# A change to a kernel

A Trainium2 kernel in Tile. Each change is traced through the code before it is run; then its result is given, and at the end why.

## The inputs

From the reference program:

~~~python
D_MODEL = 1024
BATCH = 1
SEQ = 512
DEPTH = 1
CHUNK = 64
EPS = 1e-6
RWKV_HEAD = 64
RWKV_HEADS = 8
RWKV_WIDTH = RWKV_HEADS * RWKV_HEAD
DECAY_LORA = 64
ICLR_LORA = 64
GATE_LORA = 128
GN_EPS = 64e-5
MLSTM_HEADS = 4
MLSTM_DK = 64
MLSTM_DV = 128
MLSTM_QK = MLSTM_HEADS * MLSTM_DK
MLSTM_WIDTH = MLSTM_HEADS * MLSTM_DV
CONV_WIDTH = 4
GATE_SOFTCAP = 15.0
MIX_WIDTH = RWKV_WIDTH + MLSTM_WIDTH
RWKV_COLS = 3 * RWKV_WIDTH + DECAY_LORA + ICLR_LORA + GATE_LORA
MLSTM_COLS = 2 * MLSTM_QK + 2 * MLSTM_WIDTH + 2 * MLSTM_HEADS
IN_COLS = RWKV_COLS + MLSTM_COLS
N_GROUPS = 4
EXPERTS_PER_GROUP = 8
N_EXPERTS = N_GROUPS * EXPERTS_PER_GROUP
TOP_K = 2
D_EXPERT = 256
D_CONV = D_MODEL
CONV_WIDTH_2 = 31
SSM_EXPAND = 2
D_INNER = SSM_EXPAND * D_MODEL
HEAD_DIM = 64
N_SSM_HEADS = D_INNER // HEAD_DIM
D_STATE = 128
SSM_CONV_WIDTH = 4
D_XBC = D_INNER + 2 * N_GROUPS * D_STATE
D_FF = ((8 * D_MODEL // 3 + 255) // 256) * 256
NORM_EPS = 1e-6
LN_EPS = 1e-5
def setup_inputs(seed=0):
    out = dict(first_inputs(seed))
    for name, value in second_inputs(seed + 1).items():
        if name != "x":
            out[name + "_2"] = value
    return out
def setup_inputs(seed=0):
    import zlib
    import numpy as np
    out = dict(_drawn_inputs(seed))
    spreads = {}
    factors = {'ada_b': 4.462,
     'mix_norm_w': 7.935,
     'rwkv_w_up': 22.04,
     'rwkv_k_k': 200.0,
     'rwkv_k_a': 4.494,
     'rwkv_gn_w': 64.0,
     'rwkv_gn_b': 200.0,
     'mlstm_conv_b': 200.0,
     'mlstm_i_b': 64.0,
     'mlstm_hn_w': 64.0,
     'ffn_norm_w': 31.816,
     'moe_b_group': 64.0,
     'moe_b_router': 64.0,
     'b_ada_mix_2': 5.571,
     'conv_dw_b_2': 8.0,
     'conv_ln_w_2': 3.976,
     'conv_ln_b_2': 35.732,
     'ssm_conv_b_2': 8.0,
     'd_skip_2': 8.0,
     'ssm_norm_w_2': 3.068,
     'b_ada_ffn_2': 4.781,
     'rwkv_w0': 8.0,
     'mlstm_conv_w': 8.0,
     'mlstm_f_b': 8.0}
    for name, (base, spread) in spreads.items():
        noise = np.random.default_rng([zlib.crc32(name.encode()), seed]).standard_normal(out[name].shape)
        drawn = base * np.exp(spread * noise) if base else spread * noise
        out[name] = __import__('jax').numpy.asarray(drawn.astype(out[name].dtype))
    for name, factor in factors.items():
        out[name] = (out[name] * factor).astype(out[name].dtype)
    return out
~~~

## The kernel

This version passes the check below. Parts that the changes do not touch are left out, as marked.

~~~python
import math
from contextlib import ExitStack, contextmanager
import concourse.bass as bass
import concourse.tile as tile
from concourse import mybir
from concourse._compat import with_exitstack
F32 = mybir.dt.float32
F32R = mybir.dt.float32r
I32 = mybir.dt.int32
AF = mybir.ActivationFunctionType
ALU = mybir.AluOpType
AX = mybir.AxisListType
PSUM = bass.MemoryType.PSUM
DRAM = bass.MemoryType.DRAM
# ... lines 15 to 17 left out
class Kern:
    def __init__(self, ctx, tc, a):
        self.ctx, self.tc, self.nc, self.a = ctx, tc, tc.nc, a
        self.pc = self.pg = ctx.enter_context(tc.tile_pool(name="const", bufs=1))
        self.pw = ctx.enter_context(tc.tile_pool(name="weights", bufs=1))
        self.pb = None
        self.nb = {}
        self.ps = ctx.enter_context(tc.tile_pool(name="psum", bufs=1, space=PSUM))
        self.pd = ctx.enter_context(tc.tile_pool(name="dram", bufs=1, space=DRAM))
        self.cols, self.rows = {}, {}
# ... lines 28 to 32 left out
    def stage(self, name, **nb):
        with self.tc.tile_pool(name=name, bufs=1, reuse_waits="tile") as pool:
            self.pb = self.pc = pool
            self.nb = nb
            yield
    LATER = (600, 0)
    @contextmanager
    def right(self, name):
        with self.tc.tile_pool(name=name, bufs=1, side="right", reuse_waits="tile") as pool:
# ... lines 42 to 62 left out
    def u(self, shape=(128, 512), dt=F32, name="u"):
        return self.pb.tile(list(shape), dt, name=name, tag="u2", bufs=self.nb["u2"])
    def v4(self, shape, dt=F32, name="v"):
        return self.pb.tile(list(shape), dt, name=name, tag="v4", bufs=self.nb["v4"])
    def half(self, shape, dt=F32, name="half"):
        return self.pr.tile(list(shape), dt, name=name, tag="h8", bufs=1)
    def r(self, shape, dt=F32, name="r", bufs=1):
        return self.pb.tile(list(shape), dt, name=name, tag="r_" + name, bufs=bufs)
    def big(self, shape=(128, 8, 512), dt=F32, name="big"):
        return self.pg.tile(list(shape), dt, name=name, tag="big", bufs=2)
    def keep(self, shape, dt=F32, name="keep"):
        self.uid += 1
        return self.pg.tile(list(shape), dt, name="%s_%d" % (name, self.uid))
    def mm(self, shape=(128, 512), name="mm"):
        return self.ps.tile(list(shape), F32, name=name, tag="mm", bufs=3)
    def pt(self, shape=(128, 512), name="pt"):
        return self.ps.tile(list(shape), F32, name=name, tag="pt", bufs=5)
# ... lines 80 to 84 left out
    def fetch(self, d):
        t = self.u(name="fetch")
        self.nc.gpsimd.dma_start(t, d)
        return t
    def consts(self):
        nc, pc = self.nc, self.pc
# ... lines 91 to 93 left out
        self.ident = pc.tile([128, 128], F32, name="ident")
        g.affine_select(self.ident, self.ones, pattern=[[1, 128]], base=0, channel_multiplier=-1,
                        compare_op=ALU.is_equal, fill=0.0)
        self.eps = pc.tile([128, 1], F32, name="eps")
        g.memset(self.eps, 1e-6)
        self.mhalf = pc.tile([128, 16], F32, name="mhalf")
# ... lines 100 to 102 left out
        cur, at, groups = None, 0, []
# ... lines 104 to 116 left out
        for t, rows, parts in groups:
# ... lines 118 to 133 left out
            get = lambda t, dt: self.pw.tile([128, 1024], dt, name=t, tag=t, bufs=3 if t == "wraw" else 2)
# ... lines 135 to 156 left out
        raw = self.pw.tile([128, 1024], F32, name="wraw", tag="wraw", bufs=3)
# ... lines 158 to 178 left out
        V = nc.vector
# ... lines 180 to 191 left out
    def ada_cols(self, cs, w, n0, bias, name, scale_by=None):
# ... lines 193 to 199 left out
        nc.vector.tensor_tensor(c, p, bias, op=ALU.add)
# ... lines 201 to 203 left out
    def ada_now(self, cs, w, n0, bias, name, k0, kn, scale_by=None):
        nc = self.nc
        Te = nc.tensor
# ... lines 207 to 221 left out
        pc = self.pt([128, kn], name="adap")
# ... lines 223 to 247 left out
        self.rows[name] = dst
        yield
    def row(self, name):
        r = self.v4([128, 1024], name="row")
        self.nc.gpsimd.dma_start(r, self.rows[name].to_broadcast([128, 1024]))
        return r
    def rstd(self, xs):
        nc = self.nc
        st = self.pb.tile([128, 4], F32, name="rstd", tag="stat", bufs=8)
        for j in range(2):
            junk = self.u(name="junk")
            nc.scalar.activation(junk, xs[j], AF.Square, accum_out=st[:, j:j + 1])
        nc.vector.tensor_tensor(st[:, 2:3], st[:, 0:1], st[:, 1:2], op=ALU.add)
        nc.vector.tensor_scalar(st[:, 2:3], st[:, 2:3], 1.0 / 1024, 1e-6, op0=ALU.mult, op1=ALU.add)
        nc.gpsimd.tensor_tensor(st[:, 3:4], st[:, 2:3], self.mhalf[:, 0:1], op=ALU.pow)
        return st[:, 3:4]
    def to_features(self, xs):
        out = []
        for k in range(NK):
            p = self.pt(name="xtp")
            for t in range(NT):
                self.nc.tensor.transpose(p[:, t * 128:(t + 1) * 128],
                                         xs[t][k // 4][:, (k % 4) * 128:(k % 4 + 1) * 128], self.ident)
# ... lines 271 to 273 left out
            else:
                self.nc.scalar.activation(h, p, AF.Copy)
            out.append(h)
        return out
    def modulate(self, xT, R, scale, shift, keep=False):
        hi, lo = self.big(dt=F32R, name="hhi"), self.big(dt=F32R, name="hlo")
        self.modulate_part(hi, lo, range(NK), xT, R, scale, shift, keep)
        return hi, lo
    def modulate_part(self, hi, lo, ks, xT, R, scale, shift, keep=False):
        nc = self.nc
        for k in ks:
            src, s, b = xT[k], scale[:, k:k + 1], shift[:, k:k + 1]
            x = self.u(name="xm") if keep else src
            nc.vector.scalar_tensor_tensor(x, src, s, R, op0=ALU.mult, op1=ALU.mult)
            nc.scalar.activation(hi[:, k], x, AF.Identity, bias=b)
            nc.vector.scalar_tensor_tensor(lo[:, k], x, b, hi[:, k].bitcast(F32), op0=ALU.add, op1=ALU.subtract)
    def spread(self, col4):
        p = self.pt(name="spread")
        for t in range(NT):
            self.nc.tensor.matmul(p[:, t * 128:(t + 1) * 128], col4[:, t:t + 1].to_broadcast([128, 128]), self.ident,
                                  start=True, stop=True)
        return p
    def residual(self, xsrc, w, y, gate, dst=None, nk=NK, features=True, dstT=None, logits=None, mul=None, back=False,
                 each=None):
        nc = self.nc
        Te = nc.tensor
# ... lines 300 to 302 left out
        for j in range(4):
            c0 = j * 256
            ps = [self.mm([128, 2, 256], name="pres") for _ in range(2)]
            ks = list(range(0, nk, 4))
            for n, k0 in enumerate(reversed(ks) if back else ks):
                kn = min(4, nk - k0)
                hi, lo = self.wblock(w, c0, 256, k0, kn)
                for t in range(NT):
                    s = slice(t * 128, (t + 1) * 128)
                    for k in range(kn):
                        xh, xl = y[0][k0 + k][:, s], y[1][k0 + k][:, s]
                        first = n == 0 and k == 0 and t % 2 == 0
                        last = n == len(ks) - 1 and k == kn - 1
                        o = ps[t // 2][:, t % 2]
                        Te.matmul(o, xh, hi[:, k], start=first, stop=False, skip_group_check=True)
                        Te.matmul(o, xl, hi[:, k], start=False, stop=False, skip_group_check=True)
                        Te.matmul(o, xh, lo[:, k], start=False, stop=last, skip_group_check=True)
                self.pump(2)
                if each is not None:
# ... lines 322 to 324 left out
            for i in range(2):
# ... lines 326 to 328 left out
                nc.vector.tensor_tensor(y_, ps[i], g, op=ALU.mult)
                nc.vector.tensor_tensor(x, x, y_, op=ALU.add)
                for t in range(2):
                    nc.scalar.activation(y_[:, t], x[:, t], AF.Square, accum_out=ss[:, j, 2 * i + t:2 * i + t + 1])
                if dst is not None:
# ... lines 334 to 336 left out
            for k in range(2 * j, 2 * j + 2):
# ... lines 338 to 340 left out
                for t in range(NT):
                    Te.transpose(p[:, t * 128:(t + 1) * 128],
                                 row[t // 2][:, t % 2, (k % 2) * 128:(k % 2 + 1) * 128], self.ident)
# ... lines 344 to 346 left out
                else:
                    nc.scalar.activation(h, p, AF.Copy)
                xT.append(h)
                if dstT is not None:
                    nc.gpsimd.dma_start(dstT[k], h)
                if logits is not None:
# ... lines 353 to 356 left out
            if mul is not None and j < 3:
# ... lines 358 to 361 left out
        nc.gpsimd.tensor_tensor(ss[:, 5], ss[:, 4], self.mhalf[:, 0:4], op=ALU.pow)
        return pieces, ss[:, 5], xT
    def log1pexp(self, out, z, sign):
        V, A = self.nc.vector, self.nc.scalar
        sh = [128, z.shape[1], z.shape[2]]
        t = lambda nm: self.pb.tile(sh, F32, name=nm, tag=nm, bufs=1)
        e, w, w2, p = t("lp_e"), t("lp_w"), t("lp_w2"), t("lp_p")
        A.activation(e, z, AF.Abs)
        A.activation(e, e, AF.Exp, scale=-1.0)
        V.tensor_scalar(w, e, 2.0, None, op0=ALU.add)
        V.reciprocal(w, w)
        V.tensor_tensor(w, w, e, op=ALU.mult)
        V.tensor_tensor(w2, w, w, op=ALU.mult)
        cs = [2.0 / (2 * k + 1) for k in range(9)]
        V.tensor_scalar(p, w2, cs[8], cs[7], op0=ALU.mult, op1=ALU.add)
# ... lines 377 to 379 left out
        V.tensor_tensor(p, p, w, op=ALU.mult)
        if sign > 0:
            V.scalar_tensor_tensor(out, z, 0.0, p, op0=ALU.max, op1=ALU.add)
        else:
            V.scalar_tensor_tensor(out, z, 0.0, p, op0=ALU.min, op1=ALU.subtract)
# ... lines 385 to 387 left out
    return ap.rearrange("o j (r c) -> (o j r) c", c=128)
class RWKV:
    HEADS = (slice(0, 64), slice(64, 128))
    PACE = 1
    def __init__(self, K, h, w_in):
        self.K, self.h, self.w = K, h, w_in
        nc, pc = K.nc, K.pr
        g = nc.gpsimd
        P = lambda n, w=128: pc.tile([128, w], F32, name=n)
        self.strict, self.incl = P("rw_strict", 64), P("rw_incl", 64)
        for m, op in ((self.strict, ALU.is_gt), (self.incl, ALU.is_ge)):
            g.memset(m, 1.0)
            for q in self.HEADS:
                g.affine_select(m[q], m[q], pattern=[[1, 64]], base=0, channel_multiplier=-1, compare_op=op, fill=0.0)
        self.mhead = P("rw_head")
        g.memset(self.mhead, 0.0)
        for q in self.HEADS:
            g.memset(self.mhead[q, q.start:q.stop], 1.0)
        self.mlow = P("rw_low", 64)
# ... lines 407 to 414 stand in the diff
        self.om = P("rw_om", 14)
        nc.vector.tensor_scalar(self.om, K.cols["mu"], -1.0, 1.0, op0=ALU.mult, op1=ALU.add)
        self.oka = P("rw_oka", 4)
        nc.vector.tensor_scalar(self.oka, K.cols["k_a"], -1.0, 1.0, op0=ALU.mult, op1=ALU.add)
        self.pick8 = pc.tile([128, 4, 8], F32, name="rw_pick8")
        g.memset(self.pick8, 1.0 / 64)
        for h, q in enumerate(self.HEADS):
            g.affine_select(self.pick8[q], self.pick8[q], pattern=[[2, 4], [-1, 8]], base=h, channel_multiplier=0,
                            compare_op=ALU.is_equal, fill=0.0)
        self.l8 = P("rw_l8", 1)
        g.memset(self.l8, 8.0 * math.log(2.0))
        self.pcs = pc.tile([128, 4, 8], F32, name="rw_pc")
        self.lora = [K.u(name="lora") for _ in range(2)]
        for j, n in enumerate(("rwkv_w_up", "rwkv_a_up")):
            g.memset(self.lora[j], 0.0)
            nc.sync.dma_start(self.lora[j][j * 64:j * 64 + 64], K.a[n][0])
    def shifted(self, i, name, out=None):
        K, nc = self.K, self.K.nc
        wb = K.wblock(self.w, i * 128, 128)
        p = K.mm(name="pin")
        K.proj_f(p, wb, 0, 128, self.h)
        u = K.u([128, 8, 64], name=name) if out is None else out
        p3 = p.rearrange("p (c t) -> p c t", t=64)
        mu = K.cols["mu"][:, i:i + 1]
        nc.scalar.activation(u, p3, AF.Copy, scale=self.om[:, i:i + 1])
# ... lines 440 to 443 left out
    def project(self):
        K, nc = self.K, self.K.nc
        V, A, Te = nc.vector, nc.scalar, nc.tensor
# ... lines 447 to 450 left out
        for p in range(4):
            for j, (lst, b) in enumerate(((sg, "w0"), (al, "a0"))):
                ps = K.pt(name="plora")
                Te.matmul(ps, self.lora[j][:, p * 128:(p + 1) * 128], t, start=True, stop=True)
                o = K.u(name="sg")
                A.activation(o, ps, AF.Sigmoid, bias=K.cols[b][:, p:p + 1])
# ... lines 457 to 461 left out
        for p in range(4):
            uk = flat(self.shifted(4 + p, "uk"))
            sq = K.u(name="sq")
            A.activation(sq, uk, AF.Square, scale=K.cols["k_k"][:, p:p + 1])
            ps = K.pt(name="pn2")
            Te.matmul(ps, self.mhead, sq, start=True, stop=True)
            V.tensor_scalar(sq, ps, 1e-24, None, op0=ALU.max)
            uks.append(uk)
            rns.append(sq)
        for p in range(4):
            A.activation(rns[p], rns[p], AF.Ln, scale=65536.0)
        self.q5, self.bv = [], []
        c3 = lambda x: x.rearrange("p (c t) -> p c t", t=64)
        for p in range(4):
            c1 = lambda n: K.cols[n][:, p:p + 1]
            q5 = K.pr.tile([128, 8, 5, 64], F32, name="q5", tag="q5", bufs=4)
            uk, kk = uks[p], rns[p]
            A.activation(kk, kk, AF.Exp, scale=-0.5, bias=self.l8)
# ... lines 480 to 482 left out
            Pt = K.pr.tile([128, 8, 65], F32, name="P", tag="Ppad", bufs=2)
            nc.gpsimd.memset(Pt[:, :, 0:1], 1.0)
            A.activation(Pt[:, :, 1:65], c3(L), AF.Exp, scale=-DECAY)
            iP = K.u(name="iP")
            A.activation(iP, L, AF.Exp, scale=DECAY)
# ... lines 488 to 499 left out
            pb = K.pt(name="pbon")
            Te.matmul(pb, self.mhead, k2, start=True, stop=True)
            self.shifted(8 + p, "uv", out=q5[:, :, 4])
            bv = K.u(name="bv")
            V.tensor_tensor(c3(bv), c3(pb), q5[:, :, 4], op=ALU.mult)
            self.q5.append(q5)
            self.bv.append(K.spill(bv))
    def pair(self, out, lhsT, rhs, start=True, stop=True):
        for s in self.HEADS:
            self.K.nc.tensor.matmul(out[s], lhsT[s], rhs[s], start=start, stop=stop)
    def solve(self):
        K, nc = self.K, self.K.nc
        V, A_, g = nc.vector, nc.scalar, nc.gpsimd
        self.AT = AT = K.half([128, 32, 64], name="AT")
        for p in range(4):
            for hf in range(2):
                ps = K.pt([128, 4, 64], name="pA")
                m = p * 8 + hf * 4
                for i in range(4):
                    q5 = self.q5[p][:, hf * 4 + i]
                    self.pair(ps[:, i], q5[:, 2], q5[:, 1])
                A_.activation(AT[:, m:m + 4], ps, AF.Copy)
            yield
        A = K.v4([128, 32, 32], name="Amat")
        T = self.T = K.v4([128, 32, 32], name="Tmat")
        tmp = K.v4([128, 32, 32], name="Ttmp")
# ... lines 526 to 531 left out
        for s in range(31):
# ... lines 533 to 535 left out
            V.tensor_tensor(T[:, s + 1:, :s + 1], T[:, s + 1:, :s + 1], tmp[:, :n, :s + 1], op=ALU.subtract)
            yield
    def join(self):
        K, nc = self.K, self.K.nc
        V, g = nc.vector, nc.gpsimd
        AT, T, qs = self.AT, self.T, self.qs
        DD = K.big([128, 2, 32, 64], name="DD")
        Dm, DT = DD[:, 0], DD[:, 1]
        self.TT = TT = K.big([128, 32, 128], name="TT")
        for z in (Dm, DT, TT):
            g.memset(z, 0.0)
        yield
        for q, f in qs:
            V.transpose(DT[q, :, f].rearrange("p m t -> p t m"), T[q])
            V.transpose(Dm[q, :, f].rearrange("p m t -> p t m"), T[q].rearrange("p t s -> p s t"))
            yield
        low = self.mlow[:, None, :].to_broadcast([128, 8, 64])
        for p in range(4):
            m = slice(p * 8, p * 8 + 8)
            ps = K.pt([128, 8, 64], name="pX")
            for c in range(8):
                self.pair(ps[:, c], AT[:, p * 8 + c], Dm[:, p * 8 + c])
            X = K.u([128, 8, 64], name="X")
            V.tensor_tensor(X, ps, low, op=ALU.mult)
            yield
            pT = K.pt([128, 8, 64], name="pTT")
            for c in range(8):
                self.pair(pT[:, c], X[:, c], DT[:, p * 8 + c])
            for q in self.HEADS:
                V.tensor_tensor(TT[q, m, q], DT[q, m], pT[q], op=ALU.subtract)
            yield
    def scan(self):
        K, nc = self.K, self.K.nc
        V, A, Te, g = nc.vector, nc.scalar, nc.tensor, nc.gpsimd
        tile = lambda n, w=128, b=4: K.pr.tile([128, w], F32, name=n, tag="rw_" + n, bufs=b)
        self.Y = [K.u(name="yr") for _ in range(4)]
        NX = 4
        x4s, bts = [], []
        for i in range(NX):
            x4 = K.u([128, 4, 128], name="x4")
            bt = K.pr.tile([128, 128], F32, name="rw_bt%d" % i)
            for q in self.HEADS:
# ... lines 578 to 584 left out
        def prep(n):
# ... lines 586 to 592 left out
            for i, x in enumerate((b, kx, vx)):
                Te.transpose(g1[:, i * 128:(i + 1) * 128], x, K.ident)
            s1 = tile("s1", 384, 5)
            A.activation(s1, g1, AF.Copy)
# ... lines 597 to 600 left out
            MT = tile("MT", 128, 5)
            V.tensor_tensor(MT.rearrange("p (a b) -> p a b", a=2), g2[:, 0:2],
                            self.incl[:, None, :].to_broadcast([128, 2, 64]), op=ALU.mult)
            for q in self.HEADS:
                V.tensor_tensor(BT[q, q], g2[q, 2], self.strict[q], op=ALU.mult)
            units[n] = [s1, MT, al, BT, None, None, None]
        def first(n):
            c, p = divmod(n, 4)
            s1, MT, al, BT = units[n][:4]
            q1 = K.mm([128, 512], name="pq1")
# ... lines 611 to 615 left out
            A.activation(R1, o, AF.Copy)
            units[n][4:6] = [q1, R1]
        def second(n):
# ... lines 619 to 622 left out
            SA = tile("SA")
            A.activation(SA, o, AF.Copy, scale=-1.0)
            units[n][6] = SA
        def third(n):
            c, p = divmod(n, 4)
            s1, MT, _, _, q1, _, SA = units.pop(n)
# ... lines 629 to 638 left out
            if c < 7:
                Sn = tile("St", 128, 6)
                pcc = self.pcs[:, p, c:c + 1]
                if c:
                    StP = tile("StP", 128, 3)
                    A.activation(StP, St[p], AF.Copy, scale=pcc)
# ... lines 645 to 648 left out
            V.tensor_copy(self.Y[p][:, c * 64:(c + 1) * 64], qy)
# ... lines 650 to 666 left out
        for _ in self.finish(1):
            pass
    def finish(self, half):
        K, nc = self.K, self.K.nc
        V, A, Te = nc.vector, nc.scalar, nc.tensor
        c = slice(half * 256, half * 256 + 256)
        if half == 0:
            self.gup = K.u(name="gup")
            nc.gpsimd.dma_start(self.gup, K.a["rwkv_g_up"][0])
            self.gd = K.fetch(self.gd)
            self.bv = [K.fetch(b) for b in self.bv]
            yield
        sqs = []
# ... lines 680 to 687 stand in the diff
            A.activation(sq, y, AF.Square)
            sqs.append(sq)
            yield
        pv = K.pt([8, 256], name="pvar")
        for p in range(4):
            Te.matmul(pv, self.pick8[:, p], sqs[p], start=(p == 0), stop=(p == 3))
        vr = K.u([8, 256], name="vrow")
# ... lines 695 to 697 left out
        for t in range(2):
            Te.transpose(pvt[:, t], vr[:, t * 128:(t + 1) * 128], K.ident[0:8, 0:8])
        rs = K.u([128, 2, 2, 8], name="rs")
        V.tensor_scalar(rs[:, 0], pvt, 64e-5, None, op0=ALU.add)
        nc.gpsimd.tensor_tensor(rs[:, 1].rearrange("p t h -> p (t h)"), rs[:, 0].rearrange("p t h -> p (t h)"),
                                K.mhalf, op=ALU.pow)
        wide = []
        for t in range(2):
            w = K.u([128, 8, 64], name="rsw")
            A.activation(w, rs[:, 1, t, :, None].to_broadcast([128, 8, 64]), AF.Copy)
            wide.append(w.rearrange("p h j -> p (h j)"))
        yield
        for p in range(4):
            y = self.Y[p][:, c]
            pr = K.pt([128, 2, 128], name="prs")
            for t in range(2):
                Te.matmul(pr[:, t], wide[t][:, p * 128:(p + 1) * 128], K.ident, start=True, stop=True)
            V.tensor_tensor(y, y, pr.rearrange("p t c -> p (t c)"), op=ALU.mult)
            V.tensor_scalar(y, y, K.cols["gn_w"][:, p:p + 1], K.cols["gn_b"][:, p:p + 1], op0=ALU.mult, op1=ALU.add)
            V.tensor_tensor(y, y, self.bv[p][:, c], op=ALU.add)
            pg = K.pt([128, 256], name="pgate")
            Te.matmul(pg, self.gup[:, p * 128:(p + 1) * 128], self.gd[:, c], start=True, stop=True)
            V.tensor_tensor(y, y, pg, op=ALU.mult)
            yield
class MLSTM:
# ... lines 723 to 732 stand in the diff
                        compare_op=ALU.is_ge, fill=-30000.0)
        self.gb = pc.tile([128, 8], F32, name="ml_gb")
        for j, n in enumerate(("mlstm_i_b", "mlstm_f_b")):
            nc.sync.dma_start(self.gb[:, j * 4:j * 4 + 4], K.a[n].to_broadcast([128, 4]))
    def proj(self, c0, width=128):
        K = self.K
        wb = K.wblock(self.w, 1792 + c0, width)
        p = K.mm(name="pin")
# ... lines 741 to 743 left out
    def project(self):
        K, nc = self.K, self.K.nc
        V, A, Te = nc.vector, nc.scalar, nc.tensor
# ... lines 747 to 749 left out
        gt = K.pc.tile([128, 4, 8], F32, name="gt")
        pT = K.pt([128, 4, 8], name="pgt")
        for t in range(4):
            Te.transpose(pT[:, t], gf[:, t * 128:(t + 1) * 128], K.ident[0:8, 0:8])
        V.tensor_tensor(gt, pT, self.gb[:, None, :].to_broadcast([128, 4, 8]), op=ALU.add)
        A.activation(gt, gt, AF.Tanh, scale=1.0 / 15)
        V.tensor_scalar(gt, gt, 15.0, None, op0=ALU.mult)
        K.log1pexp(gt[:, :, 4:8], gt[:, :, 4:8], sign=-1.0)
        self.gates = []
        for j in range(2):
            pj = K.pt([4, 512], name="prow")
            for t in range(4):
                Te.transpose(pj[:, t * 128:(t + 1) * 128], gt[:, t, j * 4:j * 4 + 4], K.ident)
            gj = K.u([4, 512], name="grow")
            V.tensor_copy(gj, pj)
            self.gates.append(gj)
        self.decays()
        self.qk = []
        for i in range(4):
            p = self.proj(i * 128)
            acc = K.u(name="qk")
            w = lambda j: K.cols["cw"][:, j * 4 + i:j * 4 + i + 1]
            A.activation(acc, p, AF.Identity, scale=w(3), bias=K.cols["cb"][:, i:i + 1])
            for j in range(3):
                d = 3 - j
# ... lines 775 to 781 stand in the diff
                hi, lo = K.wblock(self.w, 2304 + j * 256, 256, kh * 4, 4)
                for t in range(4):
                    s = slice(t * 128, (t + 1) * 128)
                    o = ps[t // 2][:, t % 2]
                    for k in range(4):
                        xh, xl = self.h[0][:, kh * 4 + k, s], self.h[1][:, kh * 4 + k, s]
                        Te.matmul(o, xh, hi[:, k], start=(kh == 0 and k == 0 and t % 2 == 0), stop=False,
                                  skip_group_check=True)
                        Te.matmul(o, xl, hi[:, k], start=False, stop=False, skip_group_check=True)
# ... lines 791 to 797 stand in the diff
            A.activation(o, self.proj(1024 + i * 128), AF.Sigmoid)
            self.o.append(K.spill(o))
    def decays(self):
        K, nc = self.K, self.K.nc
        V, Te = nc.vector, nc.tensor
        li, lf = self.gates
        row = lambda n: K.u([4, 512], name=n)
        m, cb, r0, r13, r2 = (row(n) for n in ("m", "cb", "R0", "R13", "R2"))
        rows = [r0, r13[:, 0:384], r2[:, 0:256], r13[:, 384:512]]
        V.tensor_tensor_scan(m, lf, li, 0.0, op0=ALU.add, op1=ALU.max)
        one = K.ones[0:4, 0:1]
        for s in range(4):
            n = 512 - 128 * s
            V.tensor_tensor_scan(rows[s], one.to_broadcast([4, n]), lf[:, s * 128:], 0.0, op0=ALU.mult, op1=ALU.add)
# ... lines 812 to 883 stand in the diff
    K.sheet([("c", vec(a["c"])), ("c2", vec(a["c_2"])), ("ada_b", vec(a["ada_b"])), ("nw", vec(a["mix_norm_w"]))], K.pg, nc.sync)
    cs, cs2 = K.silu_c("c"), K.silu_c("c2")
    K.cs2 = cs2
    ada_w, ada_b = a["ada_w"][0], K.cols["ada_b"]
    part = lambda j: ada_b[:, j * 8:(j + 1) * 8]
    xs = []
    for t in range(NT):
        xs.append([K.u(name="x") for _ in range(2)])
        for j in range(2):
            nc.sync.dma_start(xs[t][j], a["x"][0, t * 128:(t + 1) * 128, j * 512:(j + 1) * 512])
    rs = K.keep([128, 4], name="rs0")
    for t in range(NT):
        V.tensor_copy(rs[:, t:t + 1], K.rstd(xs[t]))
    xT = K.to_features(xs)
    R = K.spread(rs)
    h = K.big(dt=F32R, name="hhi"), K.big(dt=F32R, name="hlo")
    kn = 2
    for k0 in range(0, 8, kn):
        gens = [K.ada_now(cs, ada_w, 1024, part(1), "scale_m", k0, kn, K.cols["nw"]),
                K.ada_now(cs, ada_w, 0, part(0), "shift_m", k0, kn)]
        for _ in range(2):
            for g in gens:
                next(g)
        K.modulate_part(*h, range(k0, k0 + kn), xT, R, K.cols["scale_m"], K.cols["shift_m"])
    K.sheet([
# ... lines 909 to 911 left out
        ("gn_w", vec(a["rwkv_gn_w"])), ("gn_b", vec(a["rwkv_gn_b"])), ("hn_w", vec(a["mlstm_hn_w"])),
        ("cb", vec(a["mlstm_conv_b"])), ("cw", taps(a["mlstm_conv_w"])),
    ], K.pc)
# ... lines 915 to 922 left out
    K.later(K.ada_cols(cs2, w2, 1024, K.cols["b2"][:, 8:16], "scale_m2", K.cols["nw2"]))
    K.later(K.ada_cols(cs2, w2, 0, K.cols["b2"][:, 0:8], "shift_m2"))
    K.later(K.ada_row(cs2, w2, 2048, a["b_ada_mix_2"][0:1, 2048:3072], "gate_m2"))
    with K.right("rwkv") as K.pr:
# ... lines 927 to 933 left out
        Y = {}
        K.later(rw.join(), 1)
        ml.mix(Y)
# ... lines 937 to 940 left out
        for p in range(4):
            Y[p] = rw.Y[p]
        for k in range(7, -1, -1):
            K.split(yhi[:, k], ylo[:, k], Y[k])
        K.drain()
    his, los = ([y[:, k] for k in range(8)] for y in (yhi, ylo))
    x1 = [K.pd.tile([128, 512], F32, name="x1_%d" % k) for k in range(NK)]
    moe = MoE(K, x1)
    K.pm = K.late.enter_context(K.right("moe_weights"))
# ... lines 950 to 953 left out
    pieces, rstd, _ = K.residual(a["x"][0], a["w_out"][0], (his, los), gate, dstT=x1, logits=(pl, moe.wr), mul=scr,
# ... lines 955 to 958 left out
class MoE:
    CAP = 64
    def __init__(self, K, x1):
        self.K, self.x1 = K, x1
        self.ahead = []
    def router(self):
        K, nc, a = self.K, self.K.nc, self.K.a
        V, G, Te = nc.vector, nc.gpsimd, nc.tensor
        self.rev = K.keep([128, 32], name="rev")
        G.iota(self.rev, pattern=[[-1, 32]], base=32, channel_multiplier=0, allow_small_or_imprecise_dtypes=True)
        self.io = K.keep([128, 64], name="io64")
        G.iota(self.io, pattern=[[1, 64]], base=1, channel_multiplier=0, allow_small_or_imprecise_dtypes=True)
        self.e64 = K.keep([128, 32], name="e64")
        G.iota(self.e64, pattern=[[self.CAP, 32]], base=0, channel_multiplier=0, allow_small_or_imprecise_dtypes=True)
        self.before = K.pc.tile([128, 128], F32, name="before")
        G.affine_select(self.before, K.ones, pattern=[[1, 128]], base=0, channel_multiplier=-1,
                        compare_op=ALU.is_gt, fill=0.0)
        K.sheet([("scale_f", vec(K.rows["scale_f"])), ("shift_f", vec(K.rows["shift_f"]))], K.pc)
# ... lines 977 to 979 left out
        br = K.pc.tile([128, 36], F32, name="br")
# ... lines 981 to 983 left out
        for k in range(8):
            Te.matmul(p, K.cols["shift_f"][:, k:k + 1].to_broadcast([128, 128]), wr[:, k], start=(k == 0), stop=(k == 7))
        self.lc = K.pc.tile([128, 36], F32, name="lconst")
        V.tensor_tensor(self.lc, p, br, op=ALU.add)
        V.tensor_tensor(wr, wr, K.cols["scale_f"][:, :, None].to_broadcast([128, 8, 36]), op=ALU.mult)
    def first_max(self, vals, n, name):
        K, V = self.K, self.K.nc.vector
        sh = [128, 4, n]
        mx = K.r([128, 4, 1], name="mx", bufs=4)
        V.tensor_reduce(mx[:, :, 0], vals, axis=AX.X, op=ALU.max)
        eq = K.r(sh, name="eq")
        V.tensor_tensor(eq, vals, mx.to_broadcast(sh), op=ALU.is_equal)
        rev = self.rev[:, None, 32 - n:].to_broadcast(sh)
        V.tensor_tensor(eq, eq, rev, op=ALU.mult)
# ... lines 998 to 1000 left out
        V.tensor_tensor(oh, rev, t.to_broadcast(sh), op=ALU.is_equal)
        return oh, mx
    def take(self, pieces, rstd, pl, scr, shr):
        K, nc = self.K, self.K.nc
        V, A, G, Te = nc.vector, nc.scalar, nc.gpsimd, nc.tensor
# ... lines 1006 to 1028 left out
    def route(self, lg):
        K, nc = self.K, self.K.nc
        V, A, Te = nc.vector, nc.scalar, nc.tensor
# ... lines 1032 to 1036 left out
        sel = K.r([128, 4, 8], name="sel")
# ... lines 1038 to 1048 left out
        V.tensor_tensor(M, O[0], O[1], op=ALU.add)
        self.later = (gl, gm, m1, m2, O)
        return M
    def rank(self, M):
        K, nc = self.K, self.K.nc
        V, Te = nc.vector, nc.tensor
        pr = K.pt([128, 5, 32], name="prank")
# ... lines 1056 to 1062 left out
        self.pr = pr
    def weigh(self):
        K, nc = self.K, self.K.nc
        V, A = nc.vector, nc.scalar
# ... lines 1067 to 1074 left out
        ex = K.r([128, 4, 4], name="ex")
        V.tensor_tensor(ex, gl, gm.to_broadcast([128, 4, 4]), op=ALU.subtract)
# ... lines 1077 to 1082 left out
        V.tensor_tensor(e, m2, m1, op=ALU.subtract)
        A.activation(e, e, AF.Exp)
        w1 = K.r([128, 4, 1], name="w1")
        V.tensor_scalar(w1, e, 1.0, None, op0=ALU.add)
# ... lines 1087 to 1090 left out
        V.tensor_scalar(fits, rank, float(self.CAP), None, op0=ALU.is_lt)
        slot = K.r([128, 4, 32], name="slot")
        V.tensor_tensor(slot, rank, self.e64[:, None, :].to_broadcast([128, 4, 32]), op=ALU.add)
        V.tensor_tensor(slot, slot, fits, op=ALU.mult)
# ... lines 1095 to 1116 left out
        K = self.K
# ... lines 1118 to 1123 left out
        K, nc = self.K, self.K.nc
        V, A, Te = nc.vector, nc.scalar, nc.tensor
# ... lines 1126 to 1174 left out
    def experts(self):
        K, nc, a = self.K, self.K.nc, self.K.a
        V, A, G, Te = nc.vector, nc.scalar, nc.gpsimd, nc.tensor
# ... lines 1178 to 1187 left out
        for e in range(32):
# ... lines 1189 to 1223 left out
            def tail(e=e, ah=ah, al=al, wds=wds):
                yo = K.v4([64, 1024], name="yo")
                for j in range(2):
                    pd = K.mm([64, 512], name="pdn")
# ... lines 1228 to 1237 left out
    def overflow(self):
        K, nc, a = self.K, self.K.nc, self.K.a
        V, A, Te = nc.vector, nc.scalar, nc.tensor
# ... lines 1241 to 1243 left out
        with K.tc.If(most > self.CAP):
# ... lines 1245 to 1255 left out
            for e in range(32):
                act = []
                R = K.spread(self.over[:, :, e])
                for f in range(2):
                    ps = []
# ... lines 1261 to 1279 left out
    def combine(self, x3):
        K, nc = self.K, self.K.nc
        V, A, G, Te = nc.vector, nc.scalar, nc.gpsimd, nc.tensor
# ... lines 1283 to 1298 left out
        sq = None
        for t in range(NT):
# ... lines 1301 to 1313 left out
            sq = K.v4([128, 8, 128], name="sq")
# ... lines 1315 to 1318 left out
        rows = K.u([2, 512], name="srow")
# ... lines 1320 to 1346 left out
class Mixer2:
    def __init__(self, K, xsrc, h):
        self.K, self.x, self.h = K, xsrc, h
        a, nc, pc, g = K.a, K.nc, K.pc, K.nc.gpsimd
# ... lines 1351 to 1357 left out
        g.affine_select(self.tri, K.ones, pattern=[[1, 128]], base=0, channel_multiplier=-1,
                        compare_op=ALU.is_ge, fill=0.0)
        self.mean = pc.tile([128, 128], F32, name="mean1024")
# ... lines 1361 to 1372 left out
        K = self.K
# ... lines 1374 to 1378 left out
        K, nc = self.K, self.K.nc
# ... lines 1380 to 1394 left out
        K, nc = self.K, self.K.nc
        V, A = nc.vector, nc.scalar
# ... lines 1397 to 1418 left out
        V, G = self.K.nc.vector, self.K.nc.gpsimd
# ... lines 1420 to 1422 left out
    def conv_norm(self):
        K, nc = self.K, self.K.nc
        V, A, Te = nc.vector, nc.scalar, nc.tensor
        self.his, self.los = [], []
        pm = K.pt(name="pmean")
        Te.matmul(pm, self.mean, self.sum, start=True, stop=True)
        ss = self.sum
        for i in range(8):
# ... lines 1431 to 1433 left out
            else:
                sq = K.u(name="sq")
# ... lines 1436 to 1439 left out
        rs = K.spread(self.rsqrt4(self.rg[:, 4], self.col_sums(ss), 1024, 1e-5))
# ... lines 1441 to 1451 left out
        K, nc = self.K, self.K.nc
        V, A = nc.vector, nc.scalar
# ... lines 1454 to 1480 left out
        K, nc = self.K, self.K.nc
        V, A = nc.vector, nc.scalar
# ... lines 1483 to 1485 left out
        A.activation(c, p, AF.Identity, scale=w(3), bias=K.cols["sb"][:, i:i + 1])
# ... lines 1487 to 1491 left out
        K = self.K
# ... lines 1493 to 1507 left out
    def steps(self):
        K, nc = self.K, self.K.nc
        V, A, Te = nc.vector, nc.scalar, nc.tensor
# ... lines 1511 to 1519 left out
        sm = lambda n: K.pc.tile([128, 4, 32], F32, name=n)
        self.dt, da, self.acs, self.wd, self.et = sm("ss_dt"), sm("ss_da"), sm("ss_acs"), sm("ss_wd"), sm("ss_et")
        V.tensor_tensor(self.dt, pT, self.dtb[:, None, :].to_broadcast([128, 4, 32]), op=ALU.add)
        K.log1pexp(self.dt, self.dt, sign=1.0)
# ... lines 1524 to 1544 left out
    def ssd(self, g, tiles):
        K, nc = self.K, self.K.nc
        V, A, Te = nc.vector, nc.scalar, nc.tensor
# ... lines 1548 to 1557 left out
        pcb = K.pt([128, 4, 128], name="pcb")
        for c in range(4):
            Te.matmul(pcb[:, c], ch(B, c), ch(C, c), start=True, stop=True)
        cb = K.u([128, 4, 128], name="cbm")
        V.tensor_tensor(cb, pcb, self.tri[:, None, :].to_broadcast([128, 4, 128]), op=ALU.mult)
        Es, eas = [], []
        def decays(i):
# ... lines 1565 to 1572 left out
            for hh in range(2):
                for c in range(4):
                    h = 2 * i + hh
                    A.activation(E[:, hh, c], E[:, hh, c], AF.Relu, scale=-1.0,
                                 bias=self.acs[:, c, 8 * g + h:8 * g + h + 1])
# ... lines 1578 to 1583 left out
        for c in range(4):
            p = K.pt(name="pxT")
            for i in range(4):
                Te.transpose(p[:, i * 128:(i + 1) * 128], ch(X[i], c), K.ident)
# ... lines 1588 to 1594 left out
        for c in range(3):
# ... lines 1596 to 1600 left out
            if c == 0:
                A.activation(sn, p, AF.Copy)
# ... lines 1603 to 1607 left out
        for i in range(4):
# ... lines 1609 to 1611 left out
            pd, po = K.pt(name="pyd"), K.pt(name="pyo")
            for c in range(4):
                for hh in range(2):
                    s = slice(hh * 64, hh * 64 + 64)
                    h = 2 * i + hh
                    Te.matmul(pd[s, c * 128:(c + 1) * 128], xd[c][:, h * 64:h * 64 + 64], E[:, hh, c],
# ... lines 1618 to 1622 left out
            V.scalar_tensor_tensor(y, y, self.dsk[:, 4 * g + i:4 * g + i + 1], pd, op0=ALU.mult, op1=ALU.add)
# ... lines 1624 to 1626 left out
            if i == 0:
                ss = K.u(name="gsum")
                A.activation(ss, y, AF.Square)
            else:
                A.activation(z, y, AF.Square)
                V.tensor_tensor(ss, ss, z, op=ALU.add)
            yield
        rs = K.spread(self.rsqrt4(self.rg[:, g], self.col_sums(ss), 512, 1e-6))
        for i in range(4):
            y = X[i]
            w = K.cols["sn"][:, 4 * g + i:4 * g + i + 1]
            V.scalar_tensor_tensor(y, y, w, rs, op0=ALU.mult, op1=ALU.mult)
            self.y.append(y)
        yield
    def ssm_out(self):
        K, nc, a = self.K, self.K.nc, self.K.a
        V, A, Te = nc.vector, nc.scalar, nc.tensor
        gs = []
        for i in range(8):
            sg = K.u(name="sgs")
            A.activation(sg, self.proj(8224 + i * 128), AF.Copy)
# ... lines 1648 to 1660 left out
        for i in range(8):
            p = K.mm(name="pso")
# ... lines 1663 to 1670 left out
def second_mixer(K, x3, h):
    a = K.a
    m = Mixer2(K, x3, h)
    x4 = K.pd.tile([512, 1024], F32, name="x4")
# ... lines 1675 to 1683 left out
    K.sheet([("b3", vec(b)), ("nw3", vec(a["norm_ffn_w_2"]))], K.pc)
    K.later(K.ada_cols(K.cs2, w, 1024, K.cols["b3"][:, 8:16], "scale_f2", K.cols["nw3"]))
    K.later(K.ada_cols(K.cs2, w, 0, K.cols["b3"][:, 0:8], "shift_f2"))
# ... lines 1687 to 1690 left out
    _, rstd, xT = K.residual(x3, a["w_out_2"][0], (mh, ml), gate, x4)
    return x4, K.modulate(xT, K.spread(rstd), K.cols["scale_f2"], K.cols["shift_f2"])
def second_ffn(K, x4, h, dst):
    a, nc = K.a, K.nc
    V, A = nc.vector, nc.scalar
    gate = K.row("gate_f2")
    fnw = K.v4([128, 1024], name="fnw2")
# ... lines 1698 to 1700 left out
    for i in range(22):
        ps = []
        for j in range(2):
            wb = K.wblock(wi, j * 2816 + i * 128, 128)
            p = K.mm(name="pff")
            K.proj_f(p, wb, 0, 128, h)
            ps.append(p)
        s = K.u(name="sff")
        A.activation(s, ps[0], AF.Silu)
        V.tensor_tensor(s, s, ps[1], op=ALU.mult)
# ... lines 1711 to 1714 left out
    pieces, rstd, _ = K.residual(x4, a["w_ffn_down_2"][0], (his, los), gate, None, nk=22, features=False)
    for j in range(4):
        c = slice(j * 256, (j + 1) * 256)
        for i in range(2):
            x = pieces[j][i]
            for t in range(2):
                n = 2 * i + t
                V.scalar_tensor_tensor(x[:, t], x[:, t], rstd[:, n:n + 1], fnw[:, c], op0=ALU.mult, op1=ALU.mult)
            nc.sync.dma_start(dst[i * 256:(i + 1) * 256, c].rearrange("(t p) c -> p t c", p=128), x)
@with_exitstack
# ... lines 1725 to 1731 stand in the diff
    with K.stage("mix2", u2=50, v4=4):
        x4, h = second_mixer(K, x3, h)
    with K.stage("ffn", u2=58, v4=2):
        second_ffn(K, x4, h, out)
_INS = [
    "x", "c", "ada_w", "ada_b", "mix_norm_w", "w_in", "rwkv_mu", "rwkv_w0", "rwkv_w_up", "rwkv_a0",
    "rwkv_a_up", "rwkv_g_up", "rwkv_k_k", "rwkv_k_a", "rwkv_r_k", "rwkv_gn_w", "rwkv_gn_b",
# ... lines 1739 to 1745 left out
_OUTS = [((1, 512, 1024), "float32")]
def kernel(**inputs):
# ... lines 1748 to 1754 left out
    for name in _INS:
        a = _np.ascontiguousarray(inputs[name])
        arrays[f"in_{name}_dram"] = a
        args[name] = nc.dram_tensor(f"in_{name}_dram", a.shape, _mybir.dt.from_np(a.dtype),
                                    kind="ExternalInput").ap()
    shape, dtype = _OUTS[0]
    out = nc.dram_tensor("out_0_dram", shape, _mybir.dt.from_np(_np.dtype(dtype)), kind="ExternalOutput").ap()
# ... lines 1762 to 1765 left out
~~~

## The check

Each version is built for the chip and then run in the instruction-level simulator with its race detector on. The run must end, and the outputs must be finite and agree with the reference within bounds. A version can fail by a data race, a semaphore race, a deadlock, NaN or inf, wrong values, a read of memory that it has not written, or a refusal by the build. The simulator fills memory that was never written with NaN and refuses most reads of bytes that still belong to an earlier tile. Tile gives a tile its slot at its first write; tiles of one tag take their slots in the order in which the code first writes them, while other ready work may be reordered; a deadlock over slots is found when the kernel is built.

## Change 1, to the kernel above

~~~diff
--- before.py
+++ after.py
@@ -407,8 +407,6 @@
         g.memset(self.mlow, 0.0)
         for q in self.HEADS:
             g.memset(self.mlow[q.start + 32:q.stop, 0:32], 1.0)
-        self.mean = P("rw_mean")
-        g.tensor_scalar(self.mean, self.mhead, 1.0 / 64, 0.0, op0=ALU.mult, op1=ALU.add)
         self.rst = P("rw_rst", 512)
         g.memset(self.rst, 1.0)
         g.memset(self.rst.rearrange("p (c t) -> p c t", t=64)[:, :, 0:1], 0.0)
@@ -680,8 +678,8 @@
         for p in range(4):
             y = self.Y[p][:, c]
             pm = K.pt([128, 256], name="pmean")
-            Te.matmul(pm, self.mean, y, start=True, stop=True)
-            V.tensor_tensor(y, y, pm, op=ALU.subtract)
+            Te.matmul(pm, self.mhead, y, start=True, stop=True)
+            V.scalar_tensor_tensor(y, pm, -1.0 / 64, y, op0=ALU.mult, op1=ALU.add)
             if p % 2 == 0:
                 sq2 = K.u([128, 2, 256], name="sq")
             sq = sq2[:, p % 2]
@@ -723,10 +721,6 @@
     def __init__(self, K, h, w_in):
         self.K, self.h, self.w = K, h, w_in
         nc, pc, g = K.nc, K.pc, K.nc.gpsimd
-        self.pick = pc.tile([128, 4, 4], F32, name="ml_pick")
-        g.memset(self.pick, 1.0)
-        g.affine_select(self.pick, self.pick, pattern=[[1, 4], [-1, 4]], base=0, channel_multiplier=0,
-                        compare_op=ALU.is_equal, fill=0.0)
         self.neg = pc.tile([128, 128], F32, name="ml_neg")
         g.memset(self.neg, 0.0)
         g.affine_select(self.neg, self.neg, pattern=[[1, 128]], base=0, channel_multiplier=-1,
@@ -775,7 +769,9 @@
                 V.scalar_tensor_tensor(acc[:, d:], p[:, 0:512 - d], w(j), acc[:, d:], op0=ALU.mult, op1=ALU.add)
             A.activation(acc, acc, AF.Silu)
             self.qk.append(acc)
-        self.v = [K.u(name="mv") for _ in range(4)]
+        self.v = [K.pb.tile([128, 4, 129], F32, name="mv", tag="mv", bufs=4) for _ in range(4)]
+        for v in self.v:
+            nc.gpsimd.memset(v[:, :, 128:129], 1.0)
         for j in range(2):
             ps = [K.mm([128, 2, 256], name="pv") for _ in range(2)]
             for kh in range(2):
@@ -791,7 +787,8 @@
                         Te.matmul(o, xh, lo[:, k], start=False, stop=(kh == 1 and k == 3), skip_group_check=True)
                 K.pump(3, 1)
             for t in range(4):
-                A.activation(self.v[t][:, j * 256:(j + 1) * 256], ps[t // 2][:, t % 2], AF.Copy)
+                A.activation(self.v[t][:, 2 * j:2 * j + 2, 0:128],
+                             ps[t // 2][:, t % 2].rearrange("p (h d) -> p h d", d=128), AF.Copy)
         self.o = []
         for i in range(4):
             o = K.u(name="mo")
@@ -812,72 +809,75 @@
             b = slice(s * 128, s * 128 + 128)
             V.tensor_tensor(cb[:, b], li[:, b], rows[s][:, 0:128], op=ALU.subtract)
             V.tensor_tensor(rows[s], rows[s], m[:, s * 128:], op=ALU.subtract)
-        pcb = K.pt([128, 4, 4], name="pcb")
+        pcb = K.pt([128, 2, 4, 4], name="pcb")
         for t in range(4):
-            Te.transpose(pcb[:, t], cb[:, t * 128:(t + 1) * 128], K.ident[0:4, 0:4])
-        colb = K.pc.tile([128, 4, 4], F32, name="ml_colb")
-        V.tensor_copy(colb, pcb)
-        self.m, self.rows, self.colb = m, rows, colb
+            for j, x in enumerate((cb, m)):
+                Te.transpose(pcb[:, j, t], x[:, t * 128:(t + 1) * 128], K.ident[0:4, 0:4])
+        cols = K.pc.tile([128, 3, 4, 4], F32, name="ml_cols")
+        self.colb, self.em = cols[:, 0], cols[:, 2]
+        V.tensor_copy(cols[:, 0:2], pcb)
+        nc.scalar.activation(self.em, cols[:, 1], AF.Exp, scale=-2.0)
+        self.rows = []
+        for n, x in (("r0", r0), ("r13", r13), ("r2", r2)):
+            d = K.pd.tile([4, 512], F32, name="ml_" + n)
+            nc.gpsimd.dma_start(d, x)
+            self.rows.append(d)
     def mix(self, Y):
         K, nc = self.K, self.K.nc
         V, A, Te = nc.vector, nc.scalar, nc.tensor
-        m, rows, colb = self.m, self.rows, self.colb
-        li, lf = self.gates
-        pden = K.pt([4, 512], name="pden")
-        nums = []
+        colb = self.colb
+        sm = K.pc.tile([128, 3, 4, 4], F32, name="ml_sm")
+        den, ms, r = sm[:, 0], sm[:, 1], sm[:, 2]
+        def join(h, num):
+            p = K.pt([128, 512], name="pnT")
+            for t in range(4):
+                Te.transpose(p[:, t * 128:(t + 1) * 128], num[:, t], K.ident)
+            o = K.fetch(self.o[h])
+            V.scalar_tensor_tensor(o, p, K.cols["hn_w"][:, h:h + 1], o, op0=ALU.mult, op1=ALU.mult)
+            Y[4 + h] = o
+        last = None
         for h in range(4):
             r0_ = (h % 2) * 64
             q, k = self.qk[h // 2], self.qk[2 + h // 2]
-            sel = K.ident[0:4, h:h + 1].to_broadcast([4, 128])
-            sts = []
+            R = []
+            for d in self.rows:
+                e = K.u(name="ex")
+                nc.sync.dma_start(e, d[h:h + 1, :].to_broadcast([128, 512]))
+                R.append(e)
+            sts = [R[0], R[1][:, 0:384], R[2][:, 0:256], R[1][:, 384:512]]
             for s in range(4):
                 n = 512 - 128 * s
-                pe = K.pt(name="pexp")
-                Te.matmul(pe[:, :n], sel, rows[s], start=True, stop=False)
-                Te.matmul(pe[:, 0:128], K.ident, self.neg, start=False, stop=True)
-                ex = K.u(name="ex")
-                A.activation(ex[:, :n], pe[:, :n], AF.Exp, bias=colb[:, s, h:h + 1])
+                ex, cb = sts[s], colb[:, s, h:h + 1]
+                V.scalar_tensor_tensor(ex[:, 0:128], ex[:, 0:128], cb, self.neg, op0=ALU.add, op1=ALU.min)
+                A.activation(ex[:, 0:128], ex[:, 0:128], AF.Exp)
+                if n > 128:
+                    A.activation(ex[:, 128:], ex[:, 128:], AF.Exp, bias=cb)
                 pS = K.pt(name="pS")
                 Te.matmul(pS[:, :n], k[r0_:r0_ + 64, s * 128:(s + 1) * 128], q[r0_:r0_ + 64, s * 128:],
                           start=True, stop=True)
-                V.scalar_tensor_tensor(ex[:, :n], pS[:, :n], 0.125, ex[:, :n], op0=ALU.mult, op1=ALU.mult)
-                sts.append(ex[:, :n])
+                V.scalar_tensor_tensor(ex, pS[:, :n], 0.125, ex, op0=ALU.mult, op1=ALU.mult)
                 K.pump(1, 1)
-            pn = K.mm(name="pnum")
-            for s in range(4):
-                Te.matmul(pn[:, s * 128:], self.v[s][:, h * 128:(h + 1) * 128], sts[s],
-                          start=(s == 0), stop=(s == 3))
-                Te.matmul(pden[:, s * 128:], self.pick[:, h], sts[s], start=(h == 0 and s == 0),
-                          stop=(h == 3 and s == 3))
-            num = K.u(name="num")
-            A.activation(num, pn, AF.Copy)
-            nums.append(num)
-        em, ms = li, lf
-        A.activation(em, m, AF.Exp, scale=-2.0)
-        A.activation(ms, pden, AF.Square)
-        V.tensor_tensor(em, ms, em, op=ALU.max)
-        pms = K.pt([4, 512], name="pms")
-        for h in range(4):
-            sq = K.u(name="sq")
-            A.activation(sq, nums[h], AF.Square)
-            Te.matmul(pms, self.pick[:, h], sq, start=(h == 0), stop=(h == 3))
-        V.tensor_scalar(ms, pms, 1.0 / 128, None, op0=ALU.mult)
-        V.scalar_tensor_tensor(ms, em, 1e-6, ms, op0=ALU.mult, op1=ALU.add)
-        pmt = K.pt([128, 4, 4], name="pmt")
-        for t in range(4):
-            Te.transpose(pmt[:, t], ms[:, t * 128:(t + 1) * 128], K.ident[0:4, 0:4])
-        rs = K.pc.tile([128, 2, 16], F32, name="ml_rs")
-        V.tensor_copy(rs[:, 0], pmt.rearrange("p a b -> p (a b)"))
-        nc.gpsimd.tensor_tensor(rs[:, 1], rs[:, 0], K.mhalf, op=ALU.pow)
-        for h in range(4):
-            pr = K.pt(name="pbc")
+            if last is not None:
+                join(*last)
+            pn = [K.mm([128, 2, 129], name="pnum") for _ in range(2)]
             for t in range(4):
-                Te.matmul(pr[:, t * 128:(t + 1) * 128], rs[:, 1, t * 4 + h:t * 4 + h + 1].to_broadcast([128, 128]),
-                          K.ident, start=True, stop=True)
-            y, o = nums[h], K.fetch(self.o[h])
-            V.tensor_tensor(y, y, pr, op=ALU.mult)
-            V.scalar_tensor_tensor(o, y, K.cols["hn_w"][:, h:h + 1], o, op0=ALU.mult, op1=ALU.mult)
-            Y[4 + h] = o
+                for s in range(t + 1):
+                    Te.matmul(pn[t // 2][:, t % 2], sts[s][:, (t - s) * 128:(t - s + 1) * 128], self.v[s][:, h],
+                              start=(s == 0), stop=(s == t))
+            num = K.u([128, 4, 128], name="num")
+            for t in range(4):
+                A.activation(num[:, t], pn[t // 2][:, t % 2, 0:128], AF.Square, accum_out=ms[:, h, t:t + 1])
+            for i in range(2):
+                V.tensor_copy(den[:, h, 2 * i:2 * i + 2], pn[i][:, :, 128])
+            V.tensor_tensor(den[:, h], den[:, h], den[:, h], op=ALU.mult)
+            V.tensor_tensor(den[:, h], den[:, h], self.em[:, :, h], op=ALU.max)
+            V.tensor_scalar(ms[:, h], ms[:, h], 1.0 / 128, None, op0=ALU.mult)
+            V.scalar_tensor_tensor(ms[:, h], den[:, h], 1e-6, ms[:, h], op0=ALU.mult, op1=ALU.add)
+            nc.gpsimd.tensor_tensor(r[:, h], ms[:, h], K.mhalf[:, 0:4], op=ALU.pow)
+            for t in range(4):
+                A.activation(num[:, t], pn[t // 2][:, t % 2, 0:128], AF.Copy, scale=r[:, h, t:t + 1])
+            last = h, num
+        join(*last)
 def first_mixer(K):
     nc, a = K.nc, K.a
     V, A, Te = nc.vector, nc.scalar, nc.tensor
@@ -1725,7 +1725,7 @@
 def kernel_body(ctx: ExitStack, tc: tile.TileContext, a, out):
     K = Kern(ctx, tc, a)
     with ExitStack() as K.late:
-        with K.stage("mix1", u2=19, v4=5):
+        with K.stage("mix1", u2=15, v4=5):
             moe = first_mixer(K)
         with K.stage("moe", u2=5, v4=4):
             x3, h = first_moe(K, moe)
~~~

### Trace

**Step 1. The hunks in order.**
- RWKV constants: `self.mean` ("rw_mean") is removed.
- `finish`: the mean matmul takes `self.mhead`; the subtract becomes `V.scalar_tensor_tensor(y, pm, -1.0 / 64, y, ...)`.
- MLSTM constants: `self.pick` is removed.
- `project`: `self.v` moves from tag "u2" to four `[128, 4, 129]` tiles of tag "mv", with column 128 set to 1.0.
- The copies into `self.v[t]` become `[128, 2, 128]` views.
- `decays`: the transposes also cover `m`; new `cols` tile `[128, 3, 4, 4]`; `r0`, `r13`, `r2` are stored to DRAM tiles "ml_r0", "ml_r13", "ml_r2".
- `mix`: exponents come by broadcast DMA, numerators are query-major in two "mm" tiles of `[128, 2, 129]`, norms are per partition, and `join` transposes back.
- `kernel_body`: `u2` goes from 19 to 15 in stage mix1.

**Step 2. The mean in `finish`.** `mhead` is ones in each 64x64 diagonal block, so `pm` holds head sums, and `pm * (-1/64) + y` equals `y - mean`. One input is in PSUM and one in SBUF, which the Trainium skill's PSUM page permits (at most one PSUM tensor input). The later uses of `self.mean` printed are in `Mixer2`, which makes its own "mean1024". This hunk closes.

**Step 3. `pick` removed.** Its readers were the `pden` and `pms` matmuls, and both are deleted in `mix`. Nothing printed still reads it.

**Step 4. The `mv` tiles.** Are all 516 columns written? The memset `v[:, :, 128:129]` gives one column for each of four heads. For j = 0, heads 0:2 get columns 0:128; for j = 1, heads 2:4. The source `ps[t // 2][:, t % 2]` is 256 wide and splits as 2 x 128. All 4 x 129 columns are covered, and four tiles meet `bufs=4`. The growth is 4 x 2064 = 8256 bytes before padding, against 4 x 2048 = 8192 bytes released by `u2`, with the dropped constants giving more back.

**Step 5. The transposes and `cols`.** For t = 0..3 and j = 0, 1, `[4, 128]` goes to `[128, 4]` in `pcb[:, j, t]`: 32 floats, one bank. `V.tensor_copy(cols[:, 0:2], pcb)` fills the first two planes and the activation fills the third with exp(-2m). The indices are [t, h], matching `colb[:, s, h:h + 1]` and `self.em[:, :, h]`. These close.

**Step 6. The row stores.** The new loop is `for n, x in (("r0", r0), ("r13", r13), ("r2", r2))`, with `nc.gpsimd.dma_start(d, x)` moving a whole `[4, 512]` tile. Who writes all 512 columns of each?
- The views are `rows = [r0, r13[:, 0:384], r2[:, 0:256], r13[:, 384:512]]`.
- s = 0: n = 512, the scan writes `r0` 0:512.
- s = 1: n = 384, `r13` 0:384.
- s = 2: n = 512 - 256 = 256, `r2` 0:256.
- s = 3: n = 128, `r13` 384:512.

So `r0` and `r13` are full. For `r2`, the scan writes columns 0:256, and the subtract of `m[:, s * 128:]` rewrites the same view. The hunk prints the rest of `decays`, and no memset or other write touches `r2[:, 256:512]`.

The DMA therefore reads 4 partitions x 256 floats that this tile has never written. `row` is `K.u([4, 512], ...)`, tag "u2", whose slots have been used by `x`, `lora`, `gf` and more, so those bytes hold an earlier tile's data, or the fill if by chance never used. Does a tile's first write cover them? It gives the slot, not the contents. In the earlier version the matmul read `rows[s]` only, through the 256-column view, so the other half was harmless there. Here the read is unconditional and on every schedule.

**Step 7. Would the bad half matter later?** `mix` loads `d[h:h + 1, :]` into `R[2]` and uses `R[2][:, 0:256]`, so the values would not reach the output. The fault is the read itself, at the store, which the check names and the simulator refuses.

**Step 8. The exponent block.** For n > 128, columns 128: get Exp with bias `cb`; the first 128 get `min(ex + cb, neg)`. In `neg`, if allowed entries are 0 and others -30000, min gives the masked value while the exponent is at most 0. The exponent is (cumulative f - m) plus (i - cumulative f at the key), which the running maximum `m` bounds by 0, up to rounding. The mask works.

**Step 9. The numerator groups.** `sts[s][:, (t - s) * 128:...]` for t = 3, s = 1 is columns 256:384, inside 384; for t = 3, s = 3 it is 0:128. A tile is 258 floats, 1032 bytes, one bank. t = 0 ends before t = 1 issues `start`, which clears bits and not data, as the Trainium skill's PSUM page says; t = 2 ends before t = 3 likewise. `pn[i][:, :, 128]` is the sum from the ones column. `r[:, h, t]` is a `[128, 1]` scale. `ms` is written by `accum_out`, then scaled; every element precedes its reader.

**Step 10. `u2=15`.** In `mix`, head 3 holds two `qk`, three `R`, two `num` and three joined `o`: 10, plus a pumped `X`. That fits. In `finish`, four `yr`, four mLSTM outputs, `gup`, `gd` and four `bv` make 14, and `rs` with one `wide` tile makes 16. The reversed splits `for k in range(7, -1, -1)` could free the four outputs earlier, but where `finish(0)` is stepped is left out. Whether `sg` and `al` stay in SBUF in `RWKV.project` (lines 457 to 461) is also left out. A slot deadlock is possible, not shown.

**Step 11. Weighing.** The read of `r2[:, 256:512]` by its store is certain from printed lines. The slot shortage, which would be met earlier at the build, rests on unseen lines. The forecast is a refused read of bytes the tile never wrote, with deadlock as the second possibility.

Verdict before the run: it reads memory that it has not written, or goes out of bounds (chance of passing: 7 in 100).

### Result

The version deadlocked.

~~~text
DeadlockException: Deadlock detected!
Tile P_959 (needed by I-960, InstMemset from kernel.py::482) is waiting for a slot of tag 'Ppad' of pool 'rwkv' (bufs=2); all of that tag's slots are held by P_746, P_846.
Tile DD_1971 (needed by I-1973, InstMemset from kernel.py::544) is waiting for a slot of tag 'big' of pool 'const' (bufs=2); all of that tag's slots are held by hhi_204, hlo_205.
Tile sq_733 (needed by I-734, InstActivation from kernel.py::463) is waiting for a slot of tag 'u2' of pool 'mix1' (bufs=15); all of that tag's slots are held by sg_494, sg_498, sg_502, sg_506, sg_510, sg_514, sg_518, sg_522, sq_604, sq_647, sq_690, uk_597, uk_640, uk_683, uk_726.
Tile pin_978 (needed by I-979, InstMatmult from kernel.py::166) is waiting for a slot of tag 'mm' of pool 'psum' (bufs=3); all of that tag's slots are held by pin_765, pin_865, pin_919.
Tile whi_1074 (needed by I-1076, InstActivation from kernel.py::142) is waiting for a slot of tag 'whi' (without tag= or offset=, a tile's tag is its name) of pool 'weights' (bufs=2); all of that tag's slots are held by whi_1016, whi_974.
Tile wraw_1343 (needed by I-1344, InstDMACopy from kernel.py::137) is waiting for a slot of tag 'wraw' (without tag= or offset=, a tile's tag is its name) of pool 'weights' (bufs=3); all of that tag's slots are held by wraw_1072, wraw_1114, wraw_1163.
If the tiles on a line above must be live at the same time, raise bufs= for their tag or give some of them another tag.
  line 1762, in kernel: with _tile.TileContext(nc) as tc:
~~~

## Trying a fix

The `u2` line names the root. `RWKV.project` keeps eight `sg`, four `uk` and three `sq`, 15 in all, while `sq_733` needs a slot: the loop appends four of each to `uks` and `rns`, so it needs 16, and `iP` adds a 17th while likely most `sg` are live. `u2=15` set this off; step 10 left it open. The lines for `Ppad`, `big`, `mm`, `whi` and `wraw` likely follow. A repair has to give back all 19 slots, known to suffice, without 8192 more bytes per partition. So `mv` returns to `u2`, and the denominator column comes from a matmul against `K.ones`, keeping the query-major numerators. Step 6's slip is also real: `r2[:, 256:512]` is stored unwritten and broadcast in `mix`; one memset before the store cures both reads.

~~~diff
--- before.py
+++ after.py
@@ -770,7 +770,5 @@
             A.activation(acc, acc, AF.Silu)
             self.qk.append(acc)
-        self.v = [K.pb.tile([128, 4, 129], F32, name="mv", tag="mv", bufs=4) for _ in range(4)]
-        for v in self.v:
-            nc.gpsimd.memset(v[:, :, 128:129], 1.0)
+        self.v = [K.u(name="mv") for _ in range(4)]
         for j in range(2):
             ps = [K.mm([128, 2, 256], name="pv") for _ in range(2)]
@@ -788,6 +786,5 @@
                 K.pump(3, 1)
             for t in range(4):
-                A.activation(self.v[t][:, 2 * j:2 * j + 2, 0:128],
-                             ps[t // 2][:, t % 2].rearrange("p (h d) -> p h d", d=128), AF.Copy)
+                A.activation(self.v[t][:, j * 256:(j + 1) * 256], ps[t // 2][:, t % 2], AF.Copy)
         self.o = []
         for i in range(4):
@@ -818,4 +815,5 @@
         V.tensor_copy(cols[:, 0:2], pcb)
         nc.scalar.activation(self.em, cols[:, 1], AF.Exp, scale=-2.0)
+        nc.gpsimd.memset(r2[:, 256:512], 0.0)
         self.rows = []
         for n, x in (("r0", r0), ("r13", r13), ("r2", r2)):
@@ -863,6 +861,9 @@
             for t in range(4):
                 for s in range(t + 1):
-                    Te.matmul(pn[t // 2][:, t % 2], sts[s][:, (t - s) * 128:(t - s + 1) * 128], self.v[s][:, h],
-                              start=(s == 0), stop=(s == t))
+                    st = sts[s][:, (t - s) * 128:(t - s + 1) * 128]
+                    Te.matmul(pn[t // 2][:, t % 2, 0:128], st, self.v[s][:, h * 128:(h + 1) * 128],
+                              start=(s == 0), stop=(s == t), skip_group_check=True)
+                    Te.matmul(pn[t // 2][:, t % 2, 128:129], st, K.ones[:, 0:1],
+                              start=False, stop=(s == t), skip_group_check=True)
             num = K.u([128, 4, 128], name="num")
             for t in range(4):
@@ -1726,5 +1727,5 @@
     K = Kern(ctx, tc, a)
     with ExitStack() as K.late:
-        with K.stage("mix1", u2=15, v4=5):
+        with K.stage("mix1", u2=19, v4=5):
             moe = first_mixer(K)
         with K.stage("moe", u2=5, v4=4):
~~~

RWKV projection gets its former 19 slots, and large tiles take no more space than before the change. In `mix`, head 3 needs four `mv`, two `qk`, three `ex`, two `num`, three outputs and an `X`, 15 slots. Each query block's first numerator matmul clears the bank's bits, so the ones matmul behind it overwrites and later ones add. The risks are that reliance on queue order, slots held by unseen pumped work, and faults the deadlock hid; a pass is likelier than not. Chance of passing: 75 in 100.

The patched version passed the check.

The run confirms that 19 "u2" slots, with `mv` back among them, end the deadlock, which the patch cures; it was not run on a chip. It gives up the lower `u2`, the separate `mv` tag and the single 129-column matmul, now two. That 8192 more bytes would not fit was never tested, nor was the memset of `r2` alone. That a repair "has to give back all 19 slots" is not shown either: 19 suffice, but no number between 15 and 19 was tried. Which `sg` are still live beside `iP` was a guess at left-out lines.

## Why change 1 failed

The deciding rule is in "The check": tiles of one tag are first written in code order, so no later "u2" tile can pass a waiting one, and the build finds the deadlock. Before the change, `u2=19` left three slots beyond the 16 that `RWKV.project` needs once the fourth `sq` is written. `iP` stands later in the code, so it cannot take a slot before that `sq` does. For `r2` the rule is that a store may read only bytes its tile has written; formerly the matmul read only the written 256 columns.

On a chip. The build stops while the instructions are being ordered, so no program exists and nothing reaches a chip.

The trace in hindsight. Step 10 fell short by what it left out. It counted slots in `mix` and `finish` but left `RWKV.project` uncounted, because lines 457 to 461, which decide whether `sg` and `al` stay in SBUF, are left out. The printed `o = K.u(name="sg")` in a loop over two lists and four `p` points to eight kept tiles, and `uks` and `rns` print eight more. Its own `finish` count of 16 also exceeded 15, and was still closed as "possible, not shown".

Step 4 balanced bytes, 8256 against 8192, and did not ask whether the four slots removed were idle wherever "u2" is full. Step 11 then ranked a simulator fault first, though it notes itself that a shortage of slots is met earlier, at the build.

Step 6's finding is a separate fault that holds by the printed lines. No run showed it: the build stopped the first version, and the patched version already had the memset.

To carry over. When a change lowers the `bufs` of a tag, for instance because some tiles move to a tag of their own, count the live tiles that remain in the tag in every phase of the stage, including phases where the moved tiles do not exist.
